# A change to a kernel

A Trainium2 kernel in raw Bass. Each change is traced through the code before it is run; then its result is given, and at the end why.

## The inputs

From the reference program:

~~~python
D_MODEL = 1024
BATCH = 1
SEQ = 512
DEPTH = 1
ROPE_THETA = 500000.0
EPS = 1e-6
Q_BLOCK = 128
NEG = -1e30
MLA_HEADS = 8
MLA_NOPE = 64
MLA_ROPE = 32
MLA_QK = MLA_NOPE + MLA_ROPE
MLA_V = 64
MLA_Q_LORA = 768
MLA_KV_LORA = 256
NSA_HEADS = 8
NSA_KV_GROUPS = 2
NSA_REP = NSA_HEADS // NSA_KV_GROUPS
NSA_HEAD = 64
NSA_ROT = NSA_HEAD // 4
CMP_LEN = 32
CMP_STRIDE = 16
CMP_HIDDEN = 256
SEL_LEN = 64
SEL_TOP = 8
SEL_Q_BLOCK = 64
WINDOW = 256
N_NSA_BRANCH = 3
FORCE_BONUS = 1e4
KV_W = NSA_KV_GROUPS * NSA_HEAD
N_BRANCH = 2
D_FF = -(-8 * D_MODEL // (3 * 256)) * 256
N_MOD = 6
IN_SIZES = (MLA_Q_LORA, MLA_KV_LORA, MLA_ROPE, NSA_HEADS * NSA_HEAD,
            KV_W, KV_W, KV_W, KV_W, KV_W, KV_W,
            NSA_HEADS * N_NSA_BRANCH, D_MODEL, D_MODEL)
D_IN = sum(IN_SIZES)
DEPTH_2 = 2
HEAD_DIM = 64
N_HEADS = D_MODEL // HEAD_DIM
N_HEADS_A = N_HEADS // 4
N_HEADS_B = N_HEADS // 4
N_HEADS_C = N_HEADS - N_HEADS_A - N_HEADS_B
WIDTH_A = N_HEADS_A * HEAD_DIM
def setup_inputs(seed=0):
    out = dict(first_inputs(seed))
    for name, value in second_inputs(seed + 1).items():
        if name != "x":
            out[name + "_2"] = value
    return out
def setup_inputs(seed=0):
    import zlib
    import numpy as np
    out = dict(_drawn_inputs(seed))
    spreads = {}
    factors = {'norm1_gain': 8.0,
     'mla_q_a_gain': 8.0,
     'mla_kv_a_gain': 8.0,
     'mla_q_gain': 8.0,
     'mla_k_gain': 8.0,
     'nsa_q_gain': 8.0,
     'nsa_kc_gain': 8.0,
     'nsa_ks_gain': 8.0,
     'nsa_kw_gain': 8.0,
     'cmp_pos_k': 8.0,
     'cmp_w1_k': 3.048,
     'cmp_w2_k': 3.172,
     'cmp_pos_v': 4.097,
     'norm2_gain': 7.092,
     'g_mix_2': 2.992,
     'lambda_k1_2': 4.108,
     'lambda_q2_2': 2.84,
     'g_diff_2': 42.848,
     'g_ffn_2': 7.945,
     'conv_b_2': 15.498,
     'g_final_2': 22.924}
    for name, (base, spread) in spreads.items():
        noise = np.random.default_rng([zlib.crc32(name.encode()), seed]).standard_normal(out[name].shape)
        drawn = base * np.exp(spread * noise) if base else spread * noise
        out[name] = __import__('jax').numpy.asarray(drawn.astype(out[name].dtype))
    for name, factor in factors.items():
        out[name] = (out[name] * factor).astype(out[name].dtype)
    return out
~~~

## The kernel

This version passes the check below. Parts that the changes do not touch are left out, as marked.

~~~python
import math
from contextlib import ExitStack
import numpy as np
import concourse.bass as bass
from concourse import mybir
D_MODEL, SEQ = 1024, 512
P = 128
KD = D_MODEL // P
TT = SEQ // P
LAYERS = 2
MLA_HEADS, MLA_NOPE, MLA_ROPE, MLA_V = 8, 64, 32, 64
MLA_QK = MLA_NOPE + MLA_ROPE
Q_LORA, KV_LORA = 768, 256
HEADS, GROUPS, HD = 8, 2, 64
REP = HEADS // GROUPS
ROT = HD // 4
# ... lines 17 to 20 left out
WINDOW = 256
# ... lines 22 to 25 left out
NEG = 1e30
N_MOD = 6
TAIL = 312
TAIL_VW, TAIL_G, TAIL_PE = 128, 256, 280
THETA = 500000.0
LAM_INIT = [0.8 - 0.6 * math.exp(-0.3 * layer) for layer in range(LAYERS)]
DIFF = 32
# ... lines 33 to 53 left out
        self.at = {p: j for j, p in enumerate(self.order)}
        total = len(self.order)
        self.slot = [j % RING for j in range(total - 4)] + [4, 5, 6, 7]
        self.before, held = [], {}
# ... lines 58 to 60 left out
        self.after = {before: j for j, before in enumerate(self.before) if before is not None}
# ... lines 62 to 64 left out
        for what, _ in self.order:
# ... lines 66 to 90 left out
        self.parts = KD * 4 + 4 + (KD + 4) * layer
# ... lines 92 to 107 left out
FORM = {"M4": 3, "M5": 2, "M6": 0, "M7": 1}
class InputCounts:
    def __init__(self, layer):
        self.layer = layer
# ... lines 112 to 156 left out
def build(nc, xT_d, slabs_d, ada_d, c_d, cols_d, rows_d, consts_d, strips_d, pos_d, cpos_d,
          cmpw_d, cmpp_d, cmpw2_d, out_d):
    f32, f32r, i32 = mybir.dt.float32, mybir.dt.float32r, mybir.dt.int32
    ALU, ACT, AX = mybir.AluOpType, mybir.ActivationFunctionType, mybir.AxisListType
    ds = bass.ds
    ctx = ExitStack()
    with ctx:
        def sb(name, shape, dt=f32):
            return ctx.enter_context(nc.sbuf_tensor(name, shape, dt))
        def sem(name):
            return ctx.enter_context(nc.semaphore(name))
        xT = sb("xT", [P, KD, SEQ])
# ... lines 169 to 175 stand in the diff
        consts = sb("consts", [P, NCONST])
        strip2 = sb("strip2", [P, SEQ])
        mod = sb("mod", [P, N_ADA])
        trig = sb("trig", [P, 2, TT, N_FREQ])
        ctrig = sb("ctrig", [P, 2, ROT // 2])
        posi = sb("posi", [P, 2 * TT + 1], i32)
        stats = sb("stats", [P, 256])
        small = sb("small", [P, 64])
# ... lines 184 to 189 left out
        def at(name, offset, shape, dt=f32):
            n = 4 * int(np.prod(shape[1:]))
            assert offset + n <= arena_size, (name, offset + n)
            return nc.alloc_sbuf_tensor_at(name, shape, dt, offset=arena_at + offset)
        z_tail = at("z_tail", 0, [P, TT, TAIL])
# ... lines 195 to 209 left out
        n_sq = at("n_sq", 103296, [P, HEADS * TT * HD])
        ks_sq = at("ks_sq", 111488, [P, TT * GROUPS * HD])
        n_rope = at("n_rope", 111488, [P, 4, HEADS * TT * ROT // 2])
        c_h = at("c_h", 103296, [P, 2, CMP_HIDDEN])
        c_hid = at("c_hid", 105344, [P, 2, 2, 64])
        c_junk = at("c_junk", 106368, [P, HD])
# ... lines 216 to 229 stand in the diff
        cmpp = sb("cmpp", [P, 2, CMP_CHUNKS])
        c_raw = sb("c_raw", [P, HD])
        c_kb = sb("c_kb", [P, GROUPS * HD])
        c_vb = sb("c_vb", [P, GROUPS * HD])
# ... lines 234 to 276 left out
        s_low = at("s_low", 118784, [P, 2, 4, 128])
        w_sums = [s_low[:, 0], s_low[:, 1]] + [aux[:, 1, 512 * i:512 * i + 512].rearrange("p (k f) -> p k f", k=4)
                                               for i in (0, 1)]
# ... lines 280 to 288 stand in the diff
        rope_2 = at("rope_2", 114688, [P, 4, 512])
        in_form = at("in_form", 65536, [P, KD, SEQ])
        in_sums = [at(f"in_sum{i}", 49152 + 4096 * i, [P, 4, 256]) for i in range(4)]
        ys_hi = [at(f"ys_hi{i}", 81920 + 8192 * i, [P, 4, 256], f32r) for i in range(4)]
        ys_lo = [at(f"ys_lo{i}", 86016 + 8192 * i, [P, 4, 256], f32r) for i in range(4)]
        in_s2, in_s3 = (aux[:, i, :].rearrange("p (k f) -> p k f", k=4) for i in (0, 1))
        in_s4 = at("in_s4", 73728, [P, 4, 256])
        O2 = at("O2", 100352, [P, TT, D_MODEL])
# ... lines 297 to 304 left out
        PS = ctx.enter_context(nc.psum_tensor("PS", [P, 8, 512], f32))
# ... lines 306 to 320 left out
        def row(name, i=0, n=None):
            a, m = ROWS[name]
# ... lines 323 to 328 stand in the diff
        lam_c = small[:, 2:3]
        const_loaded, crow_loaded, x_loaded = sem("const_loaded"), sem("crow_loaded"), sem("x_loaded")
# ... lines 331 to 361 left out
        nsa_turned, nsa_act, nsa_dve = sem("nsa_turned"), sem("nsa_act"), sem("nsa_dve")
# ... lines 363 to 377 left out
        turned = sem("turned")
        turned_act, turned_dve = sem("turned_act"), sem("turned_dve")
# ... lines 380 to 390 left out
        in_formed, xt_sum, xt_pool, xt_hi = sem("in_formed"), sem("xt_sum"), sem("xt_pool"), sem("xt_hi")
# ... lines 392 to 453 left out
        def _(sp):
# ... lines 455 to 457 left out
            def load_slab(slot, n):
                src = slabs_d[n] if isinstance(n, int) else slabs_d[ds(n, 1)].rearrange("o p f -> (o p) f")
                sp.dma_start(raw[:, slot, :], src).then_inc(slab_loaded[slot], 16)
# ... lines 461 to 467 left out
            for dst, src in ((consts[:], consts_d), (cols[:], cols_d)):
                sp.dma_start(dst, src).then_inc(const_loaded, 16)
# ... lines 470 to 477 left out
            for dst, src in ((rows[:], rows_d.partition_broadcast(P)), (strip2[:], strips_d[0]),
# ... lines 479 to 483 left out
                sp.dma_start(dst, src).then_inc(rest_loaded, 16)
# ... lines 485 to 528 left out
        def _(pool):
# ... lines 530 to 555 left out
            def layer_low(layer, ct):
                b11, b12, b21, b22 = (t3[:, k:k + 4, q:q + 256] for k in (0, 4) for q in (0, 256))
                x1, x2, x3, x4 = x_sums
# ... lines 559 to 565 left out
                pool.wait_ge(part_ready, ct.parts + KD)
# ... lines 567 to 570 left out
                nc.gpsimd.tensor_tensor(x3[:], b22, b12, ALU.subtract).then_inc(part_ready, 1)
# ... lines 572 to 574 left out
                for n in range(PAIRS):
# ... lines 576 to 581 left out
                    low(n, "M7").then_inc(op_pool_low, 1)
# ... lines 583 to 597 left out
            def input_low(ct):
# ... lines 599 to 602 left out
                x3 = in_sums[FORM["M7"]]
                pool.wait_ge(in_formed, KD * (ct.layer + 1))
                nc.gpsimd.tensor_tensor(x3[:], in_form[:, 4:8, 256:512], in_form[:, 0:4, 256:512], ALU.subtract
# ... lines 606 to 608 left out
                    pool.drain().then_inc(slab_split, 1)
                for n in range(IN_HALVED):
                    low(n, "M1").then_inc(op_pool_low, 1)
# ... lines 612 to 625 stand in the diff
                    for half in (0, 1):
                        c = slice(1024 * half, 1024 * half + 1024)
                        pool.wait_ge(op_hi, ct.highs + 7 * IN_HALVED + 2 * s + half + 1)
# ... lines 629 to 664 left out
            def rotate(x, tmp, n):
                half = MLA_ROPE // 2
                x1, x2 = x[:, :, :, 0:half], x[:, :, :, half:MLA_ROPE]
                shape = list(x1.shape)
# ... lines 669 to 752 left out
        class Place:
            def __init__(self):
                self.meets = self.slab = self.drain = self.norms = self.bank = 0
# ... lines 756 to 758 left out
        def meeting(name, eng, at_):
            def meet(n=1):
                for _ in range(n):
                    at_.meets += 1
                    eng.drain().then_inc(arrived[name], 1)
                    for other in ("pe", "act", "dve"):
                        eng.wait_ge(arrived[other], at_.meets)
# ... lines 766 to 769 left out
        S_BANKS, PT_BANKS, O_BANKS = 4, 2, 2
        M_SLOTS, P_SLOTS, PT_SLOTS, P_PAIRS = 2, 4, 3, 8
        FILL = (1, 1, 1, 1, 1)
        FILL_2 = ()
        class Plan:
            def __init__(self, jobs):
# ... lines 776 to 780 left out
                while m < len(jobs):
                    woven = m + 1 < len(jobs) and is_pair(jobs[m + 1])
# ... lines 783 to 792 left out
                    mates += jobs[m]["mate"]
                    for j in (3, 0, 2, 1):
                        at0 = len(self.scores)
                        for g in group:
# ... lines 797 to 803 stand in the diff
                                self.together[i] = (i,)
                    m += len(group)
                paired = [t for t in tiles if is_pair(jobs[t[0]])]
                due, self.joins = {}, {}
                for t in tiles:
# ... lines 809 to 832 left out
                turn, at_step = 0, []
                for v, t in enumerate(self.values):
                    turn = max(turn, due[t])
                    if v >= PT_SLOTS + PT_BANKS:
                        turn = max(turn, at_step[v - PT_SLOTS - PT_BANKS] + 3)
                    at_step.append(turn)
                    self.turns.setdefault(turn, []).append(v)
                    self.pvs.setdefault(turn + 2, []).append(v)
                    self.takes.setdefault(turn + 3, []).append(v)
# ... lines 842 to 847 stand in the diff
            return ring[0][:, slot, 0:n] if slot < M_SLOTS else ring[2][:, 0, 0:n]
        def probs_slot(ring, slot, n):
# ... lines 850 to 856 left out
        def key_range(job, j):
            lo = max(0, j - 2) if job["window"] else 0
            return lo, j - lo + 1
        def job(q, k, v, out, strip=None, window=False, coef=None, mode="set", turned_by=None, vector=True, rows=None,
                mate=False):
            return dict(rows=rows, mate=mate, vector=vector, q=q if isinstance(q, tuple) else (q,), k=k, v=v, out=out, strip=strip, window=window, coef=coef, mode=mode, turned_by=turned_by)
        def sigm(h, b):
# ... lines 864 to 879 stand in the diff
                        O_mla[:, :, 64 * h:64 * h + 64], causal, turned_by=h + 1) for h in range(MLA_HEADS)]
        mla_turns = []
        for h in range(MLA_HEADS):
            mla_turns.append((lambda tt, h=h: q_m[:, tt, MLA_QK * h:MLA_QK * h + MLA_QK], mla_q[h]))
            mla_turns.append((lambda tt, h=h: kv_x[:, tt, h, 0:MLA_QK], mla_k[h]))
# ... lines 885 to 922 stand in the diff
            out, a, d = [], 0, 0
            for _, _, acts, dves in items:
                a, d = a + len(acts), d + len(dves)
                out.append((a, d))
            return out
        def nsa_sources(n):
# ... lines 929 to 945 stand in the diff
        HEAD = 8
        turn_step = {step: HEAD + n for n, step in enumerate((3, 8, 13, 18, 23, 28, 33, 38))}
# ... lines 948 to 951 left out
        def turn_split(src, hi, lo, n, gains=None):
# ... lines 953 to 960 left out
        def _(pe):
# ... lines 962 to 1018 left out
            def squares_mean(t, bank):
                at_.folds += 1
                pe.wait_ge(squares_folded, at_.folds)
                nc.tensor.matmul(PS[:, bank, :], mean_w, t[:, 7, :], start=True, stop=True).then_inc(mean_ready, 1)
                at_.norms += 1
            def input_halves(ct, t, inside):
# ... lines 1025 to 1037 left out
                def product(n, what):
# ... lines 1039 to 1061 left out
                    if what in ("M6", "M3", "M7"):
                        pe.wait_ge(snapped, ct.snap(n, {"M6": "M1", "M3": "M5", "M7": "M6"}[what]))
                    bank, first = in_bank(n, what), what in ("M1", "M2", "M4", "M5")
# ... lines 1065 to 1079 left out
                    last.then_inc(slab_used if what in ("M4", "M7") else op_used, 1)
# ... lines 1081 to 1199 left out
            def gates():
                ready, par = part_waits(), at_.slab % 2
                for q in range(4):
                    if q >= 2:
                        pe.wait_ge(turned_dve, at_.turn_d - (2 if q == 2 else 0))
# ... lines 1205 to 1218 left out
            def up_pairs(layer):
# ... lines 1220 to 1230 left out
                def product(n, what):
# ... lines 1232 to 1238 left out
                    if n == 0 and what in ("M5", "M6", "M7", "M4"):
                        pe.wait_ge(part_low, x_at + {"M5": 1, "M6": 2, "M7": 3, "M4": 4}[what])
# ... lines 1241 to 1249 left out
                    if what in ("M6", "M3", "M7"):
                        pe.wait_ge(snapped, ct.snaps + 3 * n + {"M6": 1, "M3": 2, "M7": 3}[what])
# ... lines 1252 to 1308 left out
            def turn(items, split=False, bank0=0, ready=None):
                counts = None if split else turned_counts(items)
                for n, it in enumerate(items):
                    src, w = it[0], (P if split else it[1])
                    if ready:
                        ready(n)
                    if n >= 8 and split:
                        pe.wait_ge(turned_dve if n % 2 else turned_act,
                                   (at_.turn_d if n % 2 else at_.turn_a) + (n - 8) // 2 + 1)
                    elif n >= 8:
                        _, _, acts, dves = items[n - 8]
                        if acts:
                            pe.wait_ge(turned_act, at_.turn_a + counts[n - 8][0])
                        if dves:
                            pe.wait_ge(turned_dve, at_.turn_d + counts[n - 8][1])
                    for tt in range(TT):
                        last = nc.tensor.transpose(PS[0:w, (bank0 + n) % 8, 128 * tt:128 * tt + 128], src(tt), ident)
                    last.then_inc(turned, 1)
# ... lines 1327 to 1332 left out
            def attend(jobs, ring, s_banks=S_BANKS, banks_ready=None, also=None, fill=FILL):
# ... lines 1334 to 1346 left out
                for step in range(plan.steps):
                    for i in plan.together.get(step, ()):
# ... lines 1349 to 1354 left out
                        if i >= s_banks:
                            pe.wait_ge(scores_masked, g0 + i - s_banks + 1)
# ... lines 1357 to 1363 stand in the diff
                        for part, (of_q, of_k) in enumerate(((0, 0), (0, 1), (1, 0))):
                            for i in plan.together[step]:
                                m, c, j, _ = plan.scores[i]
                                lo, nb = key_range(jobs[m], j)
                                rows_, wide = jobs[m]["rows"][c], max(2, nb)
                                last = nc.tensor.matmul(PS[:, i % s_banks, 0:128 * wide],
# ... lines 1370 to 1376 left out
                    for v in plan.pvs.get(step - 1, ()):
                        m, j, _ = plan.values[v]
                        lo, nb = key_range(jobs[m], j)
# ... lines 1380 to 1382 left out
                        bank, col0 = plan.home[m]
# ... lines 1384 to 1388 left out
                    for v in plan.turns.get(step, ()):
                        m, j, i = plan.values[v]
                        lo, nb = key_range(jobs[m], j)
# ... lines 1392 to 1440 left out
            def nsa_turn(n, bank):
                src = nsa_sources(n)
# ... lines 1443 to 1445 left out
            def queries_turn():
                pe.wait_ge(q_ready, 1)
                pe.wait_ge(banks_drained, 3)
                for n in range(REP):
                    nsa_turn(n, n)
# ... lines 1451 to 1457 stand in the diff
                pe.wait_ge(nsa_dve, 3)
                nsa_turn(REP, 1)
            def compressed_scores():
                pe.wait_ge(ckk_ready, 1)
                pe.wait_ge(nsa_act, 6)
                pe.wait_ge(nsa_dve, 6)
# ... lines 1464 to 1509 left out
            def tail_banks(tt):
                if tt == 0:
                    pe.wait_ge(ckk_ready, 1)
                if tt == 1:
                    pe.wait_ge(nsa_dve, 7)
# ... lines 1515 to 1544 left out
            for s in range(N_QB):
                pe.wait_ge(slab_split, at_.slab + 1)
                slab_tokens(at_.slab % 2, c_hi, c_lo, 2 * s, 2, Q_LORA, 4, 2, s == 0, s == N_QB - 1,
                            ready=lambda k: pe.wait_ge(turned_dve, base + k + 1),
                            banks_ready=(lambda tt: pe.wait_ge(turned_dve, base + 2 * tt + 2)) if s == 0 else None)
# ... lines 1550 to 1552 left out
            for tt in range(TT):
# ... lines 1554 to 1557 left out
                if tt == 3:
                    pe.wait_ge(nsa_dve, 8)
# ... lines 1560 to 1574 left out
            def mla_turn(step):
                if step in mla_step:
# ... lines 1577 to 1581 left out
                    src = mla_turns[n][0]
# ... lines 1583 to 1594 left out
            def om_bank_ready(b):
                if b < 4:
                    pe.wait_ge(turned_dve, on_turned - 3 + b)
# ... lines 1598 to 1615 left out
            for layer in range(LAYERS):
                counts = turned_counts(two_turns)
                a0, d0 = at_.turn_a, at_.turn_d
                drained5 = at_.drain + 5
                def two_turned(n):
                    pe.wait_ge(turned_act, a0 + counts[n - 1][0])
                    pe.wait_ge(turned_dve, d0 + counts[n - 1][1])
                def two_transpose(n, bank):
# ... lines 1624 to 1626 left out
                    last.then_inc(turned, 1)
# ... lines 1628 to 1646 left out
                m0, base, act0 = at_.map, at_.turn_d, at_.turn_a
# ... lines 1648 to 1691 left out
        def _(act):
# ... lines 1693 to 1800 left out
            def turn(items):
                for n, (_, w, acts, _) in enumerate(items):
                    if acts:
                        act.wait_ge(turned, at_.turn + n + 1)
                    for dst, scale in acts:
                        A(dst, PS[0:w, n % 8, :], ACT.Copy, scale=scale).then_inc(turned_act, 1)
                at_.turn += len(items)
            def turn_split_high(items, bank0=0):
                for n, (_, hi, lo, gain) in enumerate(items):
                    act.wait_ge(turned, at_.turn + n + 1)
                    A(hi, PS[:, (bank0 + n) % 8, :], ACT.Copy, scale=1.0 if gain is None else gain).then_inc(turned_act, 1)
# ... lines 1812 to 1814 left out
            def attend(jobs, ring, also=None, late=None):
# ... lines 1816 to 1818 left out
                for step in range(plan.steps):
                    if step < n:
                        m, c, j, _ = plan.scores[step]
                        _, nb = key_range(jobs[m], j)
# ... lines 1823 to 1832 left out
                    for v in plan.turns.get(step, ()):
# ... lines 1834 to 1836 left out
                        _, nb = key_range(jobs[m], j)
# ... lines 1838 to 1912 left out
            act.drain()
            A(stats[0:N_PAIR, 48:49], stats[0:N_PAIR, 48:49], ACT.Sqrt, scale=1.0 / HD, bias=eps_c[0:N_PAIR]
# ... lines 1915 to 1931 stand in the diff
            act.drain()
            for tt in range(TT):
# ... lines 1934 to 1954 left out
            A(z_tail[:], PS[:, 0:4, 0:TAIL], ACT.Copy).then_inc(banks_drained, 1)
            act.drain()
            A(kw_sq[:], z_tail[:, :, 0:128], ACT.Square).then_inc(heads_sq, 1)
# ... lines 1958 to 1960 left out
            A(z_tail[:, :, TAIL_G:TAIL_G + 24], z_tail[:, :, TAIL_G:TAIL_G + 24], ACT.Sigmoid).then_inc(sig_ready, 1)
# ... lines 1962 to 1970 left out
            def take_kv(tt):
                if tt < TT - 1:
                    act.wait_ge(kv_done, tt + 1)
                else:
                    act.wait_ge(slab_used, at_.slab + N_KVB)
                src = PS[:, (4 + 2 * tt) % 8:(4 + 2 * tt) % 8 + 2, :].rearrange("p b f -> p (b f)").rearrange(
                    "p (h d) -> p h d", d=MLA_NOPE + MLA_V)
                A(kv_x[:, tt, :, 0:MLA_NOPE], src[:, :, 0:MLA_NOPE], ACT.Copy)
                A(kv_x[:, tt, :, MLA_QK:], src[:, :, MLA_NOPE:], ACT.Copy).then_inc(kv_taken, 1)
            act.wait_ge(c_summed, 1)
            q_squares(0)
# ... lines 1982 to 1990 stand in the diff
                if step in (1, 2):
                    half = step - 1
                    act.wait_ge(mla_sum, half + 1)
                    if half:
                        A(pe_sq[:], z_tail[:, :, TAIL_PE:TAIL], ACT.Square)
# ... lines 1996 to 2246 left out
            for layer in range(LAYERS):
# ... lines 2248 to 2251 left out
                turn0 = at_.turn
# ... lines 2253 to 2292 left out
        def _(dve):
# ... lines 2294 to 2331 left out
            def residual(n, t, factor=None, gained=None, early=None, layer=None):
# ... lines 2333 to 2383 left out
                if gained is not None:
# ... lines 2385 to 2407 left out
                    dve.wait_ge(xt_hi, 4 * at_.mixes - 2)
                    form_low("M5")
            def turn(items):
                for n, (_, w, _, dves) in enumerate(items):
                    if dves:
                        dve.wait_ge(turned, at_.turn + n + 1)
                    for dst, scale in dves:
                        V.tensor_scalar(dst, PS[0:w, n % 8, :], scale, None, ALU.mult).then_inc(turned_dve, 1)
                at_.turn += len(items)
            def turn_split_low(items, bank0=0):
                for n, (_, hi, lo, gain) in enumerate(items):
                    dve.wait_ge(turned_act, at_.turn_a + n + 1)
                    V.scalar_tensor_tensor(out=lo, in0=PS[:, (bank0 + n) % 8, :], scalar=1.0 if gain is None else gain,
                                           in1=hi.bitcast(f32), op0=ALU.mult, op1=ALU.subtract
                                           ).then_inc(turned_dve, 1)
# ... lines 2423 to 2437 left out
            def rotate(x1, x2, cosv, sinv, tmp, n):
                shape = list(x1.shape)
# ... lines 2440 to 2448 left out
            def scale_heads(x, inv, gain, d0=0):
                shape = list(x.shape)
# ... lines 2451 to 2455 left out
            def attend(jobs, ring, s_banks=S_BANKS, also=None, late=None):
# ... lines 2457 to 2459 left out
                for step in range(plan.steps):
                    if step < n:
                        m, c, j, _ = plan.scores[step]
                        _, nb = key_range(jobs[m], j)
# ... lines 2464 to 2476 left out
                    for v in plan.turns.get(step, ()):
# ... lines 2478 to 2480 left out
                        _, nb = key_range(jobs[m], j)
# ... lines 2482 to 2484 left out
                        V.tensor_copy(turned_slot(ring, v, 128 * nb),
                                      PS[:, S_BANKS + v % PT_BANKS, 0:128 * nb]).then_inc(copied_dve, 1)
# ... lines 2487 to 2496 left out
            def join(ring, plan, jobs, tiles):
# ... lines 2498 to 2504 left out
                for _, j, i in tiles:
                    _, nb = key_range(jobs[m], j)
# ... lines 2507 to 2514 left out
                    then(V.tensor_tensor(inv, inv, jb["coef"], ALU.mult))
# ... lines 2516 to 2576 left out
                    first_scale(k + 1)
                first_low(k)
            at_.norms += 1
# ... lines 2580 to 2586 stand in the diff
            V.memset(q_gain[MLA_NOPE:MLA_QK, :], -MLA_QK ** -0.5)
            V.scalar_tensor_tensor(out=q_gain[0:MLA_NOPE, :], in0=q_cols[0:MLA_NOPE, 0:1], scalar=-MLA_QK ** -0.5,
                                   in1=q_cols[0:MLA_NOPE, 1:2], op0=ALU.mult, op1=ALU.mult)
# ... lines 2590 to 2644 left out
            rotate(c4[:, :, :, 0:half], c4[:, :, :, half:ROT], ctrig[0:N_PAIR, 0:1, :], ctrig[0:N_PAIR, 1:2, :],
                   c_rope, half)
            for g in range(GROUPS):
                V.tensor_scalar(c_kb[0:N_PAIR, HD * g:HD * g + HD], cr, group_mask[0:N_PAIR, g:g + 1], None, ALU.mult)
# ... lines 2649 to 2663 stand in the diff
            cm = const("cmask").rearrange("p (t n) -> p t n", t=TT).unsqueeze(2).to_broadcast([P, TT, GROUPS, N_CMP])
            for r in range(REP):
                V.tensor_tensor(
                    c_sm[:, TT * r:TT * r + TT, 0:N_PAIR].rearrange("p t (g n) -> p t g n", g=GROUPS),
                    PS[:, 2 + r // 2, 256 * (r % 2):256 * (r % 2) + 256].rearrange("p (t f) -> p t f", t=TT)
                    [:, :, 0:N_PAIR].rearrange("p t (g n) -> p t g n", g=GROUPS), cm, ALU.add)
# ... lines 2670 to 2693 left out
            for r in (2, 3):
                dve.wait_ge(c_valued, r + 1)
                V.tensor_copy(O_nsa[:].rearrange("p t (g r d) -> p r t g d", g=GROUPS, r=REP)[:, r],
                              PS[:, 4 + r, :].rearrange("p (t g d) -> p t g d", t=TT, g=GROUPS)).then_inc(c_taken_dve, 1)
# ... lines 2698 to 2783 left out
            def mlp_halves():
# ... lines 2785 to 2787 left out
                x1, x2, x3, x4 = x_sums
                V.tensor_tensor(x1[:], b12, b11, ALU.subtract).then_inc(part_ready, 1)
                then(V.tensor_tensor(x3[:], b22, b12, ALU.subtract).then_inc(part_ready, 1))
# ... lines 2791 to 2805 left out
                def sums(n):
# ... lines 2807 to 2816 left out
                    if n > 0:
                        dve.wait_ge(op_pool_low, PRODUCTS.pool_low[PRODUCTS.at["M7", n - 1]])
# ... lines 2819 to 2885 left out
            def mlp(layer):
# ... lines 2887 to 2903 left out
                def sums(n):
# ... lines 2905 to 2914 left out
                    if n > 0:
                        dve.wait_ge(op_pool_low, ct.low(n - 1, "M7"))
# ... lines 2917 to 2921 left out
                def take(n, what, bank, half, q, signal):
# ... lines 2923 to 2926 left out
                    V.tensor_tensor(to, PS[:, bank, 0:256], to, ALU.add).then_inc(signal, 1)
# ... lines 2928 to 2985 left out
            for layer in range(LAYERS):
# ... lines 2987 to 3011 left out
                def last_sums(n):
# ... lines 3013 to 3016 left out
                    if n > 0:
                        dve.wait_ge(op_pool_low, ct.low(n - 1, "M7"))
# ... lines 3019 to 3034 left out
                dve.wait_ge(xt_hi, 4 * layer + 3)
# ... lines 3036 to 3039 left out
                for n in range(IN_HALVED):
# ... lines 3041 to 3057 left out
                    take(n, "M7", 1, 1).then_inc(c22_taken, 1)
                    take(n, "M7", 1, 0).then_inc(c21_taken, 1)
# ... lines 3060 to 3072 stand in the diff
                at_.turn_a += counts[-1][0]
                dve.wait_ge(lam_ready, layer + 1)
                then(V.tensor_tensor(lam_c, small[:, 5:6], small[:, 4:5], ALU.subtract))
# ... lines 3076 to 3082 left out
                def o2_low(n, i):
                    dve.wait_ge(turned_act, at_.turn_a + n + 1)
                    V.tensor_tensor(o2_splits[i][2], PS[:, 3, :], o2_splits[i][1].bitcast(f32), ALU.subtract
                                    ).then_inc(turned_dve, 1)
                def o2_also(step):
                    if step == DIFF_SUM:
                        dve.wait_ge(diff_sq, layer + 1)
                        V.tensor_reduce(out=stats[:, 0:16], in_=sq_2[:].rearrange("p (a d) -> p a d", d=HD), op=ALU.add,
                                        axis=AX.X).then_inc(diff_sum, 1)
# ... lines 3092 to 3151 left out
    for layer in range(LAYERS):
# ... lines 3153 to 3181 left out
def mask_strips():
    dist = np.arange(P)[:, None] - (np.arange(SEQ)[None, :] - (SEQ - P))
    window = np.where((dist >= 0) & (dist < WINDOW), 0.0, NEG)
# ... lines 3185 to 3187 left out
def shape_constants():
# ... lines 3189 to 3192 left out
    parts = {"ident": np.eye(P), "mean": np.full((P, P), 1.0 / D_MODEL),
# ... lines 3194 to 3197 left out
~~~

## The check

Each version is built for the chip and then run in the instruction-level simulator with its race detector on. The run must end, and the outputs must be finite and agree with the reference within bounds. A version can fail by a data race, a semaphore race, a deadlock, NaN or inf, wrong values, a read of memory that it has not written, or a refusal by the build. The simulator fills memory that was never written with NaN and refuses most reads of bytes that still belong to an earlier tile.

## Change 1, to the kernel above

~~~diff
--- before.py
+++ after.py
@@ -169,7 +169,6 @@
         raw = sb("raw", [P, 2, SLAB])
         w_hi = sb("w_hi", [P, 2, SLAB], f32r)
         w_lo = sb("w_lo", [P, 2, SLAB], f32r)
-        aux_at = -(-nc.sbuf_base // 32) * 32
         aux = sb("aux", [P, 2, D_MODEL])
         cols = sb("cols", [P, NCOL])
         rows = sb("rows", [P, NROW])
@@ -216,14 +215,12 @@
         c_rope = at("c_rope", 106624, [P, 4, ROT // 2])
         l_sq = at("l_sq", 101248, [P, 512])
         kw_sq = at("kw_sq", 103296, [P, TT * GROUPS * HD])
-        kw_rope = at("kw_rope", 95104, [P, 4, TT * GROUPS * ROT // 2])
+        kw_rope = at("kw_rope", 105344, [P, 4, TT * GROUPS * ROT // 2])
         c_p = at("c_p", 4992, [P, REP * TT, 64])
         c_sm = at("c_sm", 9088, [P, REP * TT, 64])
         qT_n = at("qT_n", 72576, [P, HEADS, SEQ])
         qT_u = at("qT_u", 88960, [P, REP, SEQ])
-        qT_split = at("qT_split", 72576, [P, HEADS, SEQ], f32r)
-        kT_hi = at("kT_hi", 97152, [P, 2, SEQ], f32r)
-        kT_lo = [at("ksT_lo", 105344, [P, SEQ], f32r), at("kwT_lo", 95104, [P, SEQ], f32r)]
+        kT_n = at("kT_n", 97152, [P, 2, SEQ])
         O_nsa = at("O_nsa", 107392, [P, TT, HEADS * HD])
         ring_n = at("ring_n", 54144, [P, 9, SEQ])
         cmpw2 = sb("cmpw2", [P, 2, 2, HD])
@@ -280,9 +277,10 @@
         z2 = at("z2", 32768, [P, 6, TT, 512])
         t4 = at("t4", 81920, [P, KD + 1, SEQ])
         z2_split = at("z2_split", 32768, [P, 6, TT, 512], f32r)
-        T2 = at("T2", 0, [P, 16, SEQ], f32r)
+        T2 = at("T2", 0, [P, 16, SEQ])
+        T2_split = at("T2_split", 0, [P, 16, SEQ], f32r)
         T2a = at("T2a", 57344, [P, 4, SEQ], f32r)
-        T2b = nc.alloc_sbuf_tensor_at("T2b", [P, 4, SEQ], f32r, offset=aux_at)
+        T2b = aux[:].rearrange("p a (b s) -> p (a b) s", s=SEQ)
         ring_2 = at("ring_2", 81920, [P, 9, SEQ])
         ring_x = at("ring_x", 32768, [P, 4, SEQ])
         ring_y = at("ring_y", 116736, [P, 3, SEQ])
@@ -323,6 +321,7 @@
             return rows[:, a + i:a + i + (n or m)]
         ident, mean_w = const("ident"), const("mean")
         causal = const("causal")
+        halves, quarters = small[:, 32:34], small[:, 34:38]
         q_gain, q_cols, group_mask = small[:, 40:41], small[:, 42:44], small[:, 44:46]
         eps_c = small[:, 0:1]
         norm1_b = small[:, 48:56]
@@ -612,14 +611,14 @@
                     if n > 0:
                         release(n)
                     low(n, "M2").then_inc(op_pool_low, 1)
+                    if n == 0:
+                        pool.wait_ge(xt_hi, 4 * ct.layer + 4)
+                        nc.gpsimd.tensor_tensor(ys_lo[FORM["M7"]][:], x3[:], ys_hi[FORM["M7"]][:].bitcast(f32),
+                                                ALU.subtract)
                     low(n, "M4").then_inc(op_pool_low, 1)
                     if n == 0:
                         release(n)
                     release(n)
-                    if n == 0:
-                        pool.wait_ge(xt_hi, 4 * ct.layer + 4)
-                        nc.gpsimd.tensor_tensor(ys_lo[FORM["M7"]][:], x3[:], ys_hi[FORM["M7"]][:].bitcast(f32),
-                                                ALU.subtract)
                     low(n, "M7").then_inc(op_pool_low, 1)
                 for s in (0, 1):
                     slot = (ct.slot + s) % 2
@@ -797,7 +796,7 @@
                             for c in range(len(jobs[g]["q"])):
                                 self.scores.append((g, c, j, woven))
                             tiles.append((g, j, len(self.scores) - 1))
-                        if jobs[m]["mate"] or woven:
+                        if jobs[m]["mate"]:
                             self.together[at0] = (at0, at0 + 1)
                         for i in range(at0, len(self.scores)):
                             if i not in (at0, at0 + 1) or at0 not in self.together:
@@ -842,6 +841,8 @@
                 self.steps = turn + 4
         def is_pair(jb):
             return len(jb["q"]) == 2
+        def query_tile(q, j):
+            return q[:, j, :] if len(q.shape) == 3 else q[:, 128 * j:128 * j + 128]
         def key_tiles(k, rows, lo, nb):
             return k[rows, lo:lo + nb, :] if len(k.shape) == 3 else k[rows, 128 * lo:128 * (lo + nb)]
         def masked_slot(ring, slot, n):
@@ -864,16 +865,13 @@
             return z_tail[:, :, TAIL_G + 3 * h + b]
         nsa_jobs = []
         for r in range(REP):
-            for b in (1, 2):
-                for g in range(GROUPS):
-                    h = g * REP + r
-                    v = ((lambda kb, g=g: z_tail[:, kb, TAIL_VW + 64 * g:TAIL_VW + 64 + 64 * g]) if b == 2
-                         else (lambda kb, g=g: z[:, 1, kb, 384 + 64 * g:448 + 64 * g]))
-                    nsa_jobs.append(job(((qT_split[:, 2 * r, :], qT_split[:, 2 * r + 1, :]),),
-                                        (kT_hi[:, b - 1, :], kT_lo[b - 1][:]), v,
+            for g in range(GROUPS):
+                h = g * REP + r
+                for b, kslot, v in ((1, 0, lambda kb, g=g: z[:, 1, kb, 384 + 64 * g:448 + 64 * g]),
+                                    (2, 1, lambda kb, g=g: z_tail[:, kb, TAIL_VW + 64 * g:TAIL_VW + 64 + 64 * g])):
+                    nsa_jobs.append(job(qT_n[:, 2 * r + g, :], kT_n[:, kslot, :], v,
                                         O_nsa[:, :, 64 * h:64 * h + 64], strip2[:] if b == 2 else causal,
-                                        window=b == 2, coef=sigm(h, b), mode="add",
-                                        rows=(slice(64 * g, 64 * g + 64),), mate=g == 0))
+                                        window=b == 2, coef=sigm(h, b), mode="add"))
         mla_q = [qT_far[0:MLA_QK, h, :] if h < 2 else qT_n[0:MLA_QK, h - 2, :] for h in range(MLA_HEADS)]
         mla_k = [kT_near[0:MLA_QK, h, :] if h < 4 else kT_far[0:MLA_QK, h - 4, :] for h in range(MLA_HEADS)]
         mla_jobs = [job(mla_q[h], mla_k[h], lambda kb, h=h: kv_x[:, kb, h, MLA_QK:],
@@ -885,38 +883,35 @@
         MLA_STEP0, MLA_STEPS = 30, 3
         ADA_STEPS = [35 + 4 * k for k in range(KD)]
         mla_step = {MLA_STEP0 + MLA_STEPS * n: n for n in range(2 * MLA_HEADS)}
-        plain_q = [(z2_split[:, 1, :, 256 + 128 * i:384 + 128 * i], z2_split[:, 2, :, 128 * i:128 * i + 128])
-                   for i in (0, 1)]
-        diff_q = [(T2[:, 2 * i, :], T2[:, 2 * i + 1, :]) for i in (0, 1)]
-        dilated_q = [(T2[:, 12 + i, :], T2[:, 4 + i, :]) for i in range(4)]
-        plain_k = [(T2b[:, i, :], T2[:, 8 + i, :]) for i in (0, 1)]
-        diff_k = [(T2b[:, 2 + i, :], T2[:, 10 + i, :]) for i in (0, 1)]
+        plain_q = [z2[:, 1, :, 256:384], z2[:, 2, :, 0:128], z2[:, 1, :, 384:512], z2[:, 2, :, 128:256]]
+        diff_q = [T2[:, i, :] for i in (0, 1, 2, 3, 8, 9, 10, 11)]
+        dilated_q = [(T2_split[:, 12 + i, :], T2_split[:, 4 + i, :]) for i in range(4)]
         dilated_k = [(T2a[:, i, :], z2_split[:, 4, :, 128 * i:128 * i + 128]) for i in range(4)]
         two_jobs = []
-        def half_rows(h):
-            return slice(64 * (h % 2), 64 * (h % 2) + 64)
         for h in range(4):
-            other = h + 1 - 2 * (h % 2)
-            two_jobs.append(job((plain_q[other // 2],), plain_k[other // 2],
-                                lambda kb, h=other: z2[:, 2, kb, 256 + 64 * h:320 + 64 * h],
-                                O2[:, :, 512 + 64 * other:576 + 64 * other], causal, vector=False,
-                                rows=(half_rows(other),)))
-            two_jobs.append(job((diff_q[h // 2], diff_q[h // 2]), diff_k[h // 2],
+            two_jobs.append(job(plain_q[h], T2b[:, h // 2, :],
+                                lambda kb, h=h: z2[:, 2, kb, 256 + 64 * h:320 + 64 * h],
+                                O2[:, :, 512 + 64 * h:576 + 64 * h], causal, vector=False))
+            two_jobs.append(job((diff_q[2 * h], diff_q[2 * h + 1]), T2b[:, 2 + h // 2, :],
                                 lambda kb, h=h: z2[:, 1, kb, 64 * h:64 * h + 64],
-                                O2[:, :, 768 + 64 * h:832 + 64 * h], causal, vector=False,
-                                rows=tuple(slice(64 * (h % 2) + DIFF * c, 64 * (h % 2) + DIFF * c + DIFF)
-                                           for c in (0, 1))))
+                                O2[:, :, 768 + 64 * h:832 + 64 * h], causal, vector=False))
         for h in range(8):
             two_jobs.append(job((dilated_q[h // 2],), dilated_k[h // 2],
                                 lambda kb, h=h: z2[:, 5, kb, 64 * h:64 * h + 64],
-                                O2[:, :, 64 * h:64 * h + 64], strip2[:], rows=(half_rows(h),), mate=h % 2 == 0))
+                                O2[:, :, 64 * h:64 * h + 64], strip2[:],
+                                rows=(slice(64 * (h % 2), 64 * (h % 2) + 64),), mate=h % 2 == 0))
         DILATED_AT = 48
         DIFF_SQ, DIFF_SUM, DIFF_ROOT, DIFF_SCALE = 58, 60, 62, 64
         O2_TURNS = [(56, 4, 3), (59, 5, 7), (63, 0, 10), (67, 6, 8), (70, 7, 8), (73, 1, 12), (80, 2, 14)]
         o2_step = {step: n for n, (step, _, _) in enumerate(O2_TURNS)}
+        def whole(n, src, w, dst, scale):
+            return (src, w, [(dst, scale)], []) if n % 2 == 0 else (src, w, [], [(dst, scale)])
+        def apart(n, src, slots, masks):
+            parts = [(slots[i], masks[:, i:i + 1]) for i in range(masks.shape[1])]
+            return (src, P, parts, []) if n % 2 == 0 else (src, P, [], parts)
         def split_turn(src, homes, scale):
             hi, lo = homes
-            return (src, P, [(hi, scale)], [(lo, hi, scale)])
+            return (src, P, [(hi, scale)], [(lo, scale, hi)])
         def laid(bank, dst):
             return bank.rearrange("p (t d) -> p t d", t=TT) if len(dst.shape) == 3 and len(bank.shape) == 2 else bank
         def turned_counts(items):
@@ -929,17 +924,17 @@
             if n < REP:
                 return lambda tt: z[:, 0, tt, 128 * n:128 * n + 128]
             return (lambda tt: z[:, 1, tt, 256:384]) if n == REP else (lambda tt: z_tail[:, tt, 0:128])
-        def nsa_split(n):
+        def nsa_parts(n):
             if n < REP:
-                return qT_split[:, 2 * n, :], qT_split[:, 2 * n + 1, :], -HD ** -0.5
-            return kT_hi[:, n - REP, :], kT_lo[n - REP][:], 1.0
-        NSA_HIGH = {0: 2, 1: 3, 2: 5, 3: 6, REP: 7, REP + 1: 8}
+                return [(qT_u[:, n, :], -HD ** -0.5)] + [(qT_n[:, 2 * n + g, :], halves[:, g:g + 1])
+                                                        for g in range(GROUPS)]
+            return [(kT_n[:, n - REP, :], 1.0)]
         def two_src(chunk, at0):
             return lambda tt: z2[:, chunk, tt, at0:at0 + 128]
-        two_turns = [split_turn(two_src(2, 128 * i), plain_k[i], 1.0) for i in range(2)]
-        two_turns += [split_turn(two_src(0, 256 + 128 * i), diff_k[i], 1.0) for i in range(2)]
-        two_turns += [split_turn(two_src(1, 256 + 128 * i), plain_q[i], -HD ** -0.5) for i in range(2)]
-        two_turns += [split_turn(two_src(0, 128 * i), diff_q[i], -DIFF ** -0.5) for i in range(2)]
+        two_turns = [whole(i, two_src(2, 128 * i), P, T2b[:, i, :], 1.0) for i in range(2)]
+        two_turns += [whole(i, two_src(0, 256 + 128 * i), P, T2b[:, 2 + i, :], 1.0) for i in range(2)]
+        two_turns += [apart(i, two_src(1, 256 + 128 * i), plain_q[2 * i:2 * i + 2], halves) for i in range(2)]
+        two_turns += [apart(i, two_src(0, 128 * i), diff_q[4 * i:4 * i + 4], quarters) for i in range(2)]
         two_turns += [split_turn(two_src(3, 128 * i), dilated_q[i], -HD ** -0.5) for i in range(4)]
         two_turns += [split_turn(two_src(4, 128 * i), dilated_k[i], 1.0) for i in range(4)]
         two_turn_chunk = [2] * 2 + [0] * 2 + [1] * 2 + [0] * 2 + [3] * 4 + [4] * 4
@@ -1357,7 +1352,7 @@
                     if step in plan.together and jobs[plan.scores[step][0]]["rows"] is None:
                         m, c, j, _ = plan.scores[step]
                         lo, nb = key_range(jobs[m], j)
-                        nc.tensor.matmul(PS[:, step % s_banks, 0:128 * nb], jobs[m]["q"][c][:, 128 * j:128 * j + 128],
+                        nc.tensor.matmul(PS[:, step % s_banks, 0:128 * nb], query_tile(jobs[m]["q"][c], j),
                                          jobs[m]["k"][:, 128 * lo:128 * (lo + nb)], start=True, stop=True
                                          ).then_inc(scores_ready, 1)
                     elif step in plan.together:
@@ -1451,7 +1446,6 @@
             def keys_turn():
                 pe.wait_ge(ck_ready, 1)
                 pe.wait_ge(nsa_act, 3)
-                pe.wait_ge(nsa_dve, 1)
                 nc.tensor.transpose(PS[:, 0, 0:N_PAIR], c_kb[0:N_PAIR, :], ident[0:N_PAIR, 0:N_PAIR]
                                     ).then_inc(ck_turned, 1)
                 pe.wait_ge(ks_ready, 1)
@@ -1915,17 +1909,12 @@
               ).then_inc(ck_root, 1)
             for tt in range(TT):
                 latent_squares(0, z[:, 2, tt, :], tt)
-            def nsa_high(n, bank):
+            for n in (0, 2):
                 act.wait_ge(nsa_turned, n + 1)
-                hi, _, scale = nsa_split(n)
-                A(hi, PS[:, bank, :], ACT.Copy, scale=scale).then_inc(nsa_act, 1)
-            for n in range(REP):
-                nsa_high(n, n)
-                if n % 2 == 0:
-                    A(qT_u[:, n, :], PS[:, n, :], ACT.Copy, scale=-HD ** -0.5).then_inc(nsa_act, 1)
+                for dst, scale in nsa_parts(n):
+                    A(dst, PS[:, n, :], ACT.Copy, scale=scale).then_inc(nsa_act, 1)
             act.wait_ge(ck_turned, 1)
             A(c_kkT[:], PS[:, 0, 0:N_PAIR], ACT.Copy).then_inc(ckk_ready, 1)
-            nsa_high(REP, 1)
             act.wait_ge(c_shifted, 1)
             A(c_p[:, :, 0:N_PAIR], c_sm[:, :, 0:N_PAIR], ACT.Exp, scale=-1.0).then_inc(c_probs, 1)
             take(3, 4, 8)
@@ -1982,9 +1971,7 @@
             take_kv(0)
             act.wait_ge(q_taken_dve, 2)
             q_squares(1)
-            take_kv(1)
-            nsa_high(REP + 1, 3)
-            for tt in (2, 3):
+            for tt in (1, 2, 3):
                 take_kv(tt)
             act.drain()
             def mla_also(step):
@@ -2580,7 +2567,11 @@
             at_.roots += 1
             at_.part += KD
             dve.wait_ge(rest_loaded, 16 * 9)
+            V.tensor_reduce(halves, ident.rearrange("p (a b) -> p a b", b=HD), axis=AX.X, op=ALU.add)
+            V.tensor_reduce(quarters, ident.rearrange("p (a b) -> p a b", b=DIFF), axis=AX.X, op=ALU.add)
             dve.drain()
+            V.tensor_scalar(halves, halves, -HD ** -0.5, None, ALU.mult)
+            V.tensor_scalar(quarters, quarters, -DIFF ** -0.5, None, ALU.mult)
             V.memset(c_vb[:], 0.0)
             for g in range(GROUPS):
                 V.tensor_reduce(group_mask[:, g:g + 1], ident[:, N_CMP * g:N_CMP * g + N_CMP], axis=AX.X, op=ALU.add)
@@ -2649,15 +2640,9 @@
             dve.drain().then_inc(ck_ready, 1)
             def take_turned(n, bank):
                 dve.wait_ge(nsa_turned, n + 1)
-                dve.wait_ge(nsa_act, NSA_HIGH[n])
-                hi, lo, scale = nsa_split(n)
-                V.scalar_tensor_tensor(out=lo, in0=PS[:, bank, :], scalar=scale, in1=hi.bitcast(f32), op0=ALU.mult,
-                                       op1=ALU.subtract).then_inc(nsa_dve, 1)
-                if n in (1, 3):
-                    V.tensor_scalar(qT_u[:, n, :], PS[:, bank, :], -HD ** -0.5, None, ALU.mult).then_inc(nsa_dve, 1)
-            take_turned(0, 0)
+                for dst, scale in nsa_parts(n):
+                    V.tensor_scalar(dst, PS[:, bank, :], scale, None, ALU.mult).then_inc(nsa_dve, 1)
             take_turned(1, 1)
-            take_turned(2, 2)
             take_turned(3, 3)
             take_turned(REP, 1)
             dve.wait_ge(c_scored, 1)
@@ -3060,13 +3045,21 @@
                     dve.drain().then_inc(banks_drained, 1)
                 rope(IN_HALVED)
                 counts, act0 = turned_counts(two_turns), at_.turn_a
+                turn0 = at_.turn
                 def two_taken(n):
                     _, _, _, dves = two_turns[n]
-                    dve.wait_ge(turned_act, act0 + counts[n][0])
-                    for dst, hi, scale in dves:
-                        V.scalar_tensor_tensor(out=dst, in0=laid(PS[:, n % 4 if n < HEAD else 3, :], dst), scalar=scale,
-                                               in1=laid(hi.bitcast(f32), dst), op0=ALU.mult, op1=ALU.subtract
-                                               ).then_inc(turned_dve, 1)
+                    if n < HEAD and dves:
+                        dve.wait_ge(turned, turn0 + n + 1)
+                    if n >= HEAD:
+                        dve.wait_ge(turned_act, act0 + counts[n][0])
+                    for dst, scale, *rest in dves:
+                        if rest:
+                            V.scalar_tensor_tensor(out=dst, in0=laid(PS[:, 3, :], dst), scalar=scale,
+                                                   in1=laid(rest[0].bitcast(f32), dst), op0=ALU.mult, op1=ALU.subtract
+                                                   ).then_inc(turned_dve, 1)
+                        else:
+                            V.tensor_scalar(dst, laid(PS[:, n % 4, :], dst), scale, None, ALU.mult
+                                            ).then_inc(turned_dve, 1)
                 for n in range(HEAD):
                     two_taken(n)
                 at_.turn += len(two_turns)
~~~

### Trace

1. The diff, in order.
 - `aux_at` goes and `T2b` becomes an f32 view of `aux`.
 - `kw_rope` moves to 105344; `qT_split`, `kT_hi` and `kT_lo` give way to `qT_n` and `kT_n`.
 - `T2` becomes f32, with alias `T2_split`.
 - `halves` and `quarters` take `small[:, 32:38]`.
 - The Pool's `ys_lo` subtraction moves ahead of `low(n, "M4")`.
 - `together` drops `or woven`; `query_tile` is added.
 - The NSA, plain and differential jobs use masked f32 queries.
 - `nsa_act` and `nsa_dve` producers change, and `keys_turn` loses a wait.
 - The masks are computed on Vector.
 - `two_taken` gets two paths.

2. Arena addresses. `qT_n` is 8*512*4 = 16384 bytes, 72576 to 88960. `qT_u` runs to 97152, and `kT_n` (4096) to 101248, where `l_sq` starts. `kw_rope` is 4*64*4 = 1024 bytes, 105344 to 106368, which is exactly `c_hid` (2*2*64*4 = 1024). Can the two be live together? `c_hid` belongs to the compression that ends in `c_kb`, `ck_ready` and `ck_turned`. The kw tail is later: PE's `tail_banks` waits `ckk_ready` at tt 0, and ACT then copies `z_tail` and squares into `kw_sq`, itself over `c_h`. The rotation follows those squares, so `c_hid` has been consumed. `c_junk` begins at 106368, untouched. The overlap is separated in time.

3. NSA semaphores. ACT takes n = 0 and 2 with three parts each: `nsa_act` reaches 3, then 6. Vector's n = 1 gives `nsa_dve` 3, n = 3 gives 6, REP gives 7, and REP+1 (call in lines left out) gives 8.
 - `keys_turn` writes bank 0 after `nsa_act` 3: all three ACT reads of bank 0 are done. The removed `nsa_dve` 1 covered a Vector read of bank 0 that no longer exists.
 - `nsa_turn(REP, 1)` waits `nsa_dve` 3: the three Vector reads of bank 1.
 - `compressed_scores` waits 6 and 6: banks 2 and 3 and all of `qT_u`.
 - `tail_banks` waits 7, which is `kT_n[:, 0]`; the tt 3 wait of 8 is bank 3.
 Could a shown wait need `nsa_act` 7 or 8? Those values were used only by `NSA_HIGH`, deleted. No printed wait is left short.

4. Masks. `ident.rearrange` with b = 64 gives [128, 2, 64], reduced into two columns; b = 32 gives four. `dve.drain()` stands between the reduces and the in-place scalings by -HD**-0.5 and -DIFF**-0.5. The Trainium skill warns that Vector's pipeline flush alone does not make a same-engine read after write safe, so this drain is needed, and it is there. The scaled masks are then read far later: by Vector after further drains, and by ACT after `nsa_turned`, which PE sends after `q_ready`. Scalar-column ACT scale is legal: the skill describes a per-partition pointer scale. Columns 32 to 37 do not meet 0, 2, 4, 5, 40 to 45 or 48 to 55 in the printed lines; other uses are left out.

5. NSA values. For r = 0, g = 1: h = 4, query `qT_n[:, 1]`, zero outside partitions 64 to 127; key `kT_n` over all 128 partitions. Zero rows add nothing, so the contraction equals the former 64-row one. b = 1 takes slot 0, `causal`, and `z[:, 1, kb, 448:512]`; b = 2 takes slot 1, `strip2`, and `z_tail` at 192. The last, r = 3, g = 1, uses slot 7 and h = 7. All agree with the removed table.

6. MLA reuse of `qT_n`. If `mla_turn` runs during these jobs, is a slot overwritten early? Head h is turned at step 30 + 6h into slot h - 2, so slot s at 42 + 6s. Slot s is scored at steps 8s to 8s+7. s = 0: 42 against 7. s = 5: 72 against 47. Each transpose follows the last score on PE, and its copy follows the transpose. Closed.

7. Consecutive jobs now add into one `O_nsa` slice, where formerly another group stood between. The additions are all on Vector, but most of that code is left out; the printed part uses `then(...)` for a dependent step. No failure follows from what is printed.

8. The plan. For a woven pair, `together[at0]` no longer joins two scores; the `at0 not in self.together` test then gives each its own entry. The `rows is None` branch issues one product per step into `step % s_banks`, with one `scores_ready`. Had the woven pair stayed, that branch would have skipped one score; dropping it matches. Total remains 4*4*3 = 48 = `DILATED_AT`. Dilated jobs keep `mate` and `rows`, so each mate pair still takes the split loop.

9. Second-layer turns. Items 0, 2, 4, 6 go to ACT and 1, 3, 5, 7 to Vector. Item 5 writes `z2[:, 1, :, 384:512]` and `z2[:, 2, :, 128:256]`: its own already transposed source, and item 1's. `laid` gives the bank the same [P, 4, 128] shape, and `query_tile` takes `q[:, j, :]`. Item 7 fills `T2` 8 to 11 with four quarter masks; h = 2 then reads 8 and 9 with key `T2b[:, 3]`. Dilated slots 4 to 7 and 12 to 15 stay clear.

10. Waits for these. Vector waits `turned` at turn0 + n + 1 for n < 8, with turn0 taken before `at_.turn` grows; items of 8 up wait `turned_act`. PE's `two_turned` waits both counts from `turned_counts`, which includes multi-part items. Tuple order changes in `split_turn` to (lo, scale, hi), and `two_taken` unpacks `dst, scale, *rest` accordingly.

11. Types. Dilated operands are still written through f32r views `T2_split`, `T2a`, `z2_split`. Plain and differential products use f32 on both sides. `T2b` splits 1024 into 2*512, giving [P, 4, 512].

12. Pool's move. The subtraction now waits `xt_hi` 4L+4 before `low` of M4. Does ACT's fourth high depend on that M4 low? It needs `x3`, formed by the Pool earlier, before any `low`. ACT's order is left out; no printed line ties that high to M4's low. PE's signal remains the later M7 increment, so `ys_lo[1]` is still written earlier on the Pool queue. Operands are all SBUF, legal there.

13. Forecast: a pass. The riskiest new access is `kw_rope` over `c_hid`, closed by the `ckk_ready` order; the Pool's earlier wait and the hidden additions are the remaining doubt.

Verdict before the run: it passes the check (chance of passing: 77 in 100).

### Result

The version deadlocked.

~~~text
DeadlockException: Deadlock detected!
simulate(): machine quiescent with 36 timeline(s) still parked — deadlock:
  core 0 I-16943: parked on SemWait { wait: SyncWait { sync_type: semaphore, id: 225, ant_name: Some("scores_masked"), wait_mode: sem_ge_imm, wait_value: Some(102), wait_reg: None }, receive_overhead_ns: 8 }
  core 0 I-21068: parked on SemWait { wait: SyncWait { sync_type: semaphore, id: 224, ant_name: Some("scores_ready"), wait_mode: sem_ge_imm, wait_value: Some(102), wait_reg: None }, receive_overhead_ns: 11 }
  core 0 I-23317: parked on SemWait { wait: SyncWait { sync_type: semaphore, id: 123, ant_name: Some("slab_split"), wait_mode: sem_ge_reg, wait_value: None, wait_reg: Some("SP_tmp_353") }, receive_overhead_ns: 0 }
  core 0 I-7957: parked on SemWait { wait: SyncWait { sync_type: semaphore, id: 225, ant_name: Some("scores_masked"), wait_mode: sem_ge_imm, wait_value: Some(102), wait_reg: None }, receive_overhead_ns: 29 }
[cut]
~~~

## Trying a fix

In the printed part, one timeline waits for `scores_ready` 102; two wait for `scores_masked` 102. NSA (64) and MLA (32) scores make 96, so 102 needs a sixth second-layer score. Each woven plain and differential `j` appends three scores. With `or woven` dropped, the loop first sets `together[at0]`. At `at0 + 1`, `at0 not in self.together` is therefore false and no entry is made; step 8 misread this. Scores 1, 4 and 7 are never issued. With three score banks (likely; the call is left out), PE at score 8 waits for 96 + 8 - 3 + 1 = 102, after only five signals, 101. The list is cut. Every score outside a mate pair needs an entry. Testing `mate` directly supplies it; restoring `or woven` would lose a score in the plain branch.

~~~diff
--- before.py
+++ after.py
@@ -800,5 +800,5 @@
                             self.together[at0] = (at0, at0 + 1)
                         for i in range(at0, len(self.scores)):
-                            if i not in (at0, at0 + 1) or at0 not in self.together:
+                            if i not in (at0, at0 + 1) or not jobs[m]["mate"]:
                                 self.together[i] = (i,)
                     m += len(group)
~~~

Each woven triple now gets three entries, so the plain branch issues and signals all three, and 102 is reached. Mate pairs keep one joint entry, and single jobs are unchanged, so the score totals stay 96 and 80. The remaining risk is that the second layer's woven scores, turns and values have not yet run to the end: a left-out wait or a bank reuse could show a fault hidden so far. A pass is likely. Chance of passing: 85 in 100.

The patched version passed the check.

The run confirms the missing entries: with one condition changed, every woven score is issued and the deadlock is gone. The patch cures the fault, adds no wait and gives up no part of the change. The three score banks were a guess at a left-out call, which the pass does not test. What the try calls second-layer scores are those of `two_jobs`: with 80 scores a pass, the sixth of them falls in the first trip of the loop over `LAYERS`. The patched version was not run on a chip.

## Why change 1 failed

The rule comes from the code: PE issues only what `plan.together` holds, while the consumers count each entry of `self.scores`. Before the change, `or woven` filled `together[at0]` with both scores ahead of the loop, so the loop skipped the two and the joint entry issued them.

A chip would be expected to hang too (not run): the instructions are missing, and the Trainium skill's page on debugging hangs names unsatisfiable semaphore waits as a cause.

The trace in hindsight. Step 8 went wrong. It said that "the `at0 not in self.together` test then gives each its own entry", evaluating that test once for the group, as if the loop body left `self.together` unchanged. The body is `self.together[i] = (i,)`, so its first trip falsifies the clause for the second.

The step did see that `or woven` had to go, since the `rows is None` branch issues one product per step, but it ran no trips of the loop that remained. Its 48 counts entries of `self.scores`, which is right but does not count what PE issues. Step 13's forecast of a pass was false with it, and its list of remaining doubts left out the plan.

The doubt in steps 12 and 13 about the Pool's moved subtraction was no fault: the patched version keeps that move and passes.

To carry over. When a change alters how a table is filled and a loop both tests and fills that table, run every trip of the loop, then compare the number of items issued from the table with the number that its consumers wait for.
